# SSD chunk work: causal masking moved from the per-head decay tiles to the shared C·B product, with GpSimd elementwise steps moved to the Vector and Scalar engines

A Trainium2 kernel in Tile, reviewed for correctness before it was run.

## The reference

~~~python
import jax, jax.numpy as jnp
from jax import lax
import numpy as np
D_MODEL = 2048
BATCH = 1
SEQ = 256
DEPTH = 1
CHUNK = 64
SB_HEADS = 16
SB_HEAD_DIM = 128
SB_WIDTH = SB_HEADS * SB_HEAD_DIM
SB_BLOCK = 128
SSD_EXPAND = 2
SSD_INNER = SSD_EXPAND * D_MODEL
SSD_HEAD_DIM = 64
SSD_HEADS = SSD_INNER // SSD_HEAD_DIM
SSD_GROUPS = 8
SSD_STATE = 128
SSD_CONV = 4
SSD_XBC = SSD_INNER + 2 * SSD_GROUPS * SSD_STATE
SSD_CHUNK = CHUNK
D_FF = 5632
FFN_CONV = 3
N_GATES = 2
SPLITS = (SB_WIDTH, SB_WIDTH, SB_WIDTH, SSD_INNER, SSD_XBC, SSD_HEADS, D_MODEL, D_MODEL)
N_IN = sum(SPLITS)
EPS = 1e-6
kernel_name = "hybrid_sb_ssd_convffn_block"
def rms_norm(x, g):
    xf = x.astype(jnp.float32)
    y = xf * lax.rsqrt(jnp.mean(xf * xf, axis=-1, keepdims=True) + EPS)
    return (y * g.astype(jnp.float32)).astype(x.dtype)
def causal_dwconv(x, w, b):
    k_len = w.shape[0]
    s = x.shape[1]
    xp = jnp.pad(x, ((0, 0), (k_len - 1, 0), (0, 0)))
    y = b
    for k in range(k_len):
        y = y + xp[:, k:k + s] * w[k]
    return y
def stick_breaking_attention(q, k, v):
    b, h, s, dh = q.shape
    nb = s // SB_BLOCK
    scale = dh ** -0.5
    q_blocks = q.reshape(b, h, nb, SB_BLOCK, dh).transpose(2, 0, 1, 3, 4)
    k_pos = jnp.arange(s)
    def block(args):
        q_blk, i = args
        z = jnp.einsum('bhqd,bhkd->bhqk', q_blk, k).astype(jnp.float32) * scale
        q_pos = i * SB_BLOCK + jnp.arange(SB_BLOCK)
        mask = k_pos[None, :] < q_pos[:, None]
        log_keep = jnp.where(mask, jax.nn.log_sigmoid(-z), 0.0)
        after = lax.cumsum(log_keep, axis=3, reverse=True) - log_keep
        w = jnp.where(mask, jnp.exp(jax.nn.log_sigmoid(z) + after), 0.0)
        return jnp.einsum('bhqk,bhkd->bhqd', w.astype(v.dtype), v)
    out = lax.map(block, (q_blocks, jnp.arange(nb)))
    return out.transpose(1, 2, 0, 3, 4).reshape(b, h, s, dh)
def ssd_scan(xh, dt, a, bm, cm):
    b, s, h, p = xh.shape
    g, n = bm.shape[-2:]
    hg = h // g
    nc, l = s // SSD_CHUNK, SSD_CHUNK
    x = (xh * dt[..., None]).reshape(b, nc, l, g, hg, p)
    la = (dt * a).astype(jnp.float32).reshape(b, nc, l, g, hg).transpose(0, 3, 4, 1, 2)
    cs = jnp.cumsum(la, axis=-1)
    bm = bm.reshape(b, nc, l, g, n)
    cm = cm.reshape(b, nc, l, g, n)
    causal = jnp.tril(jnp.ones((l, l), dtype=bool))
    seg = cs[..., :, None] - cs[..., None, :]
    decay = jnp.exp(jnp.where(causal, seg, -jnp.inf))
    cb = jnp.einsum('bclgn,bcsgn->bcgls', cm, bm)
    y_diag = jnp.einsum('bcgls,bghcls,bcsghp->bclghp', cb, decay, x)
    decay_to_end = jnp.exp(cs[..., -1:] - cs)
    states = jnp.einsum('bclgn,bghcl,bclghp->bcghpn', bm, decay_to_end, x)
    chunk_decay = jnp.exp(cs[..., -1])
    def step(carry, inp):
        st, dec = inp
        return carry * dec[..., None, None] + st, carry
    init = jnp.zeros((b, g, hg, p, n), dtype=states.dtype)
    _, prev = lax.scan(step, init, (states.transpose(1, 0, 2, 3, 4, 5), chunk_decay.transpose(3, 0, 1, 2)))
    prev = prev.transpose(1, 0, 2, 3, 4, 5)
    y_off = jnp.einsum('bclgn,bcghpn,bghcl->bclghp', cm, prev, jnp.exp(cs))
    return (y_diag + y_off).reshape(b, s, h, p).astype(xh.dtype)
def setup_inputs(seed: int = 0) -> dict:
    key = jax.random.key(seed)
    ks = jax.random.split(key, 24)
    nrm = lambda k, shape, scale: jax.random.normal(k, shape, jnp.float32) * scale
    gain = lambda k, dim: 1.0 + 0.05 * jax.random.normal(k, (DEPTH, dim), jnp.float32)
    dt0 = jnp.exp(jax.random.uniform(ks[5], (DEPTH, SSD_HEADS), jnp.float32, np.log(1e-3), np.log(1e-1)))
    return {
        "x": nrm(ks[0], (BATCH, SEQ, D_MODEL), 1.0),
        "norm_mix_pre": gain(ks[1], D_MODEL),
        "w_in": nrm(ks[2], (DEPTH, D_MODEL, N_IN), D_MODEL ** -0.5),
        "ssd_conv_w": nrm(ks[3], (DEPTH, SSD_CONV, SSD_XBC), SSD_CONV ** -0.5),
        "ssd_conv_b": nrm(ks[4], (DEPTH, SSD_XBC), 0.01),
        "dt_bias": dt0 + jnp.log(-jnp.expm1(-dt0)),
        "a_log": jnp.log(jax.random.uniform(ks[6], (DEPTH, SSD_HEADS), jnp.float32, 1.0, 16.0)),
        "d_skip": gain(ks[7], SSD_HEADS),
        "ssd_norm": gain(ks[8], SSD_INNER),
        "w_sb_proj": nrm(ks[9], (DEPTH, SB_WIDTH, D_MODEL), SB_WIDTH ** -0.5),
        "w_ssd_proj": nrm(ks[10], (DEPTH, SSD_INNER, D_MODEL), SSD_INNER ** -0.5),
        "w_out": nrm(ks[11], (DEPTH, D_MODEL, D_MODEL), D_MODEL ** -0.5),
        "norm_mix_post": gain(ks[12], D_MODEL),
        "norm_ffn_pre": gain(ks[13], D_MODEL),
        "w_up": nrm(ks[14], (DEPTH, D_MODEL, 2 * D_FF), D_MODEL ** -0.5),
        "ffn_conv_w": nrm(ks[15], (DEPTH, FFN_CONV, 2 * D_FF), FFN_CONV ** -0.5),
        "ffn_conv_b": nrm(ks[16], (DEPTH, 2 * D_FF), 0.01),
        "w_down": nrm(ks[17], (DEPTH, D_FF, D_MODEL), D_FF ** -0.5),
        "norm_ffn_post": gain(ks[18], D_MODEL),
    }
def reference(x, norm_mix_pre, w_in, ssd_conv_w, ssd_conv_b, dt_bias, a_log, d_skip, ssd_norm,
              w_sb_proj, w_ssd_proj, w_out, norm_mix_post, norm_ffn_pre, w_up, ffn_conv_w,
              ffn_conv_b, w_down, norm_ffn_post):
    b, s, _ = x.shape
    cuts = list(np.cumsum(SPLITS)[:-1])
    for i in range(DEPTH):
        h = rms_norm(x, norm_mix_pre[i])
        proj = h @ w_in[i]
        q, k, v, z, xbc, dt, g_sb, g_ssd = jnp.split(proj, cuts, axis=-1)
        to_heads = lambda t: t.reshape(b, s, SB_HEADS, SB_HEAD_DIM).transpose(0, 2, 1, 3)
        o_sb = stick_breaking_attention(to_heads(q), to_heads(k), to_heads(v))
        o_sb = o_sb.transpose(0, 2, 1, 3).reshape(b, s, SB_WIDTH)
        xbc = jax.nn.silu(causal_dwconv(xbc, ssd_conv_w[i], ssd_conv_b[i]))
        xs, bm, cm = jnp.split(xbc, [SSD_INNER, SSD_INNER + SSD_GROUPS * SSD_STATE], axis=-1)
        dt = jax.nn.softplus(dt + dt_bias[i])
        a = -jnp.exp(a_log[i])
        xh = xs.reshape(b, s, SSD_HEADS, SSD_HEAD_DIM)
        y = ssd_scan(xh, dt, a,
                     bm.reshape(b, s, SSD_GROUPS, SSD_STATE),
                     cm.reshape(b, s, SSD_GROUPS, SSD_STATE))
        y = (y + xh * d_skip[i][:, None]).reshape(b, s, SSD_INNER) * jax.nn.silu(z)
        y = rms_norm(y.reshape(b, s, SSD_GROUPS, SSD_INNER // SSD_GROUPS),
                     ssd_norm[i].reshape(SSD_GROUPS, SSD_INNER // SSD_GROUPS)).reshape(b, s, SSD_INNER)
        merged = (jax.nn.sigmoid(g_sb) * (o_sb @ w_sb_proj[i])
                  + jax.nn.sigmoid(g_ssd) * (y @ w_ssd_proj[i]))
        x = x + rms_norm(merged @ w_out[i], norm_mix_post[i])
        h = rms_norm(x, norm_ffn_pre[i])
        u = causal_dwconv(h @ w_up[i], ffn_conv_w[i], ffn_conv_b[i])
        gate, val = jnp.split(u, [D_FF], axis=-1)
        f = (jax.nn.gelu(gate, approximate=True) * val) @ w_down[i]
        x = x + rms_norm(f, norm_ffn_post[i])
    return x
_drawn_inputs = setup_inputs
def setup_inputs(seed=0):
    import zlib
    import numpy as np
    out = dict(_drawn_inputs(seed))
    spreads = {}
    factors = {'ssd_conv_b': 5.898, 'ffn_conv_b': 6.889}
    for name, (base, spread) in spreads.items():
        noise = np.random.default_rng([zlib.crc32(name.encode()), seed]).standard_normal(out[name].shape)
        drawn = base * np.exp(spread * noise) if base else spread * noise
        out[name] = __import__('jax').numpy.asarray(drawn.astype(out[name].dtype))
    for name, factor in factors.items():
        out[name] = (out[name] * factor).astype(out[name].dtype)
    return out
~~~

## The kernel before

This version passed the check below.

~~~python
from contextlib import ExitStack
import numpy as np
import concourse.bass as bass
import concourse.tile as tile
from concourse import mybir
from concourse.masks import make_identity
from concourse._compat import with_exitstack
F32 = mybir.dt.float32
F32R = mybir.dt.float32r
AF = mybir.ActivationFunctionType
ALU = mybir.AluOpType
AX = mybir.AxisListType
PSUM = bass.MemoryType.PSUM
P = 128
T = 256
KT = 16
GROUPS = 8
FF_T = 44
EPS = 1e-6
SCALE = 128 ** -0.5
C_CW = 0
C_CB = C_CW + 48 * 4
C_FW = C_CB + 48
C_FB = C_FW + 88 * 3
C_N = KT + C_FB + 88
LNEXP = "natural_log_exp_and_others"
ACT_DVE = {mybir.EngineType.Activation, mybir.EngineType.DVE}
WBUFS = 5
RBUFS = 5
@with_exitstack
def block_kernel(ctx, tc, xT, xN, wts, vecs, rows, hvec, dskip, gain, out):
    nc = tc.nc
    n_units = wts.shape[0]
    const = ctx.enter_context(tc.tile_pool(name="const", bufs=1))
    wraw = ctx.enter_context(tc.tile_pool(name="wraw", bufs=RBUFS))
    wspl = ctx.enter_context(tc.tile_pool(name="wspl", bufs=WBUFS))
    slots = ctx.enter_context(tc.tile_pool(name="slots", bufs=15))
    dram = ctx.enter_context(tc.tile_pool(name="dram", bufs=1, space=bass.MemoryType.DRAM))
    pmm = ctx.enter_context(tc.tile_pool(name="pmm", bufs=4, space=PSUM))
    work = ctx.enter_context(ExitStack())
    tmp = work.enter_context(tc.tile_pool(name="tmp_a", bufs=2))
    paux = work.enter_context(tc.tile_pool(name="paux_a", bufs=4, space=PSUM))
    def slot(dtype, shape, name):
        return slots.tile([P] + shape, dtype, tag="slot", name=name)
    def act_chunk(name):
        return slot(F32R, [4, 2, T], name)
    def split(hi, lo, src):
        nc.scalar.copy(hi, src)
        nc.vector.tensor_tensor(lo, src, hi.bitcast(F32), op=ALU.subtract)
    def lnexp():
        tc.keep_in_program_order(nc.scalar.preload_act_table_set(LNEXP))
    raw_t, spl_t = {}, {}
    state = {"u": 0, "at": 0}
    def load(u, parts=1):
        raw = wraw.tile([P, 1024], F32, tag="raw", name=f"raw{u}")
        n = 1024 // parts
        for i in range(parts):
            nc.sync.dma_start(raw[:, i * n:(i + 1) * n], wts[u][:, i * n:(i + 1) * n])
        raw_t[u] = raw
    def prep(parts=1):
        v = state["u"]
        state["u"] += 1
        if v not in raw_t:
            load(v)
        raw = raw_t.pop(v)
        hi = wspl.tile([P, 1024], F32R, tag="whi", name=f"whi{v}")
        lo = wspl.tile([P, 1024], F32R, tag="wlo", name=f"wlo{v}")
        spl_t[v] = (hi, lo)
        n = 1024 // parts
        for i in range(parts):
            w = slice(i * n, (i + 1) * n)
            split(hi[:, w], lo[:, w], raw[:, w])
            yield
    def unit(ahead=WBUFS - 2):
        u = state["at"]
        state["at"] += 1
        while state["u"] <= min(u + ahead, n_units - 1):
            for _ in prep():
                pass
        return spl_t.pop(u)
    def mm_bank(name):
        return pmm.tile([P, 512], F32, tag="mm", name=name)
    def feat_tile(ps, hi, lo, c, act, k, last):
        w = slice(c * P, (c + 1) * P)
        nc.tensor.matmul(ps, hi[:, w], act[:, k % 4, :, :].rearrange("p s t -> p (s t)"), start=(k == 0), stop=last)
        nc.tensor.matmul(ps[:, :T], lo[:, w], act[:, k % 4, 0, :], start=False, stop=last, skip_group_check=True)
    def feat_mm(acts, name):
        ps = mm_bank(name)
        for k in range(KT):
            if k % 8 == 0:
                hi, lo = unit()
            feat_tile(ps, hi, lo, k % 8, acts[k // 4], k, k == KT - 1)
        return ps
    def feat_mms(acts, pss):
        for kc in range(4):
            for i, ps in enumerate(pss):
                if i % 2 == 0:
                    hi, lo = unit()
                for k in range(4):
                    feat_tile(ps, hi, lo, 4 * (i % 2) + k, acts[kc], 4 * kc + k, 4 * kc + k == KT - 1)
    def feat_sum(ps, dst):
        nc.scalar.copy(dst, ps[:, T:])
        nc.vector.tensor_tensor(dst, dst, ps[:, :T], op=ALU.add)
    def tok_mm(acts, nk, name):
        pss = [mm_bank(f"{name}_{t}") for t in range(2)]
        for k in range(nk):
            if k % 2 == 0:
                hi, lo = unit()
            w = slice(k % 2 * 512, k % 2 * 512 + 512)
            for t in range(2):
                ah, al = (acts[k // 4][:, k % 4, s, t * P:(t + 1) * P] for s in range(2))
                nc.tensor.matmul(pss[t], ah, hi[:, w], start=(k == 0), stop=False)
                nc.tensor.matmul(pss[t], ah, lo[:, w], start=False, stop=False)
                nc.tensor.matmul(pss[t], al, hi[:, w], start=False, stop=(k == nk - 1))
            if k % 4 == 3:
                pump()
        return pss
    bg = []
    def pump():
        if bg:
            try:
                next(bg[0])
            except StopIteration:
                bg.pop(0)
    def drain():
        while bg:
            pump()
    gpre = const.tile([P, KT], F32, name="gpre")
    nc.scalar.dma_start(gpre, vecs[:, 0:KT])
    vec = const.tile([P, C_N - KT], F32, name="vec")
    a_ch, x_raw = [], []
    for c in range(4):
        xr = slot(F32, [4, T], f"x{c}")
        nc.sync.dma_start(xr, xT[:, 4 * c:4 * c + 4, :])
        for u in range(2 * c, min(2 * c + 2, RBUFS)):
            load(u, 2 if u == 0 else 1)
        x_raw.append(xr)
    nc.sync.dma_start(vec, vecs[:, KT:])
    hv = const.tile([64, 2], F32, name="hv")
    nc.sync.dma_start(hv, hvec)
    with tc.manual_schedule(engines=ACT_DVE):
        lnexp()
        for c in range(4):
            ac = act_chunk(f"a{c}")
            steps = prep(2 if c == 0 else 1)
            for j in range(4):
                g = gpre[:, 4 * c + j:4 * c + j + 1]
                nc.scalar.activation(ac[:, j, 0, :], x_raw[c][:, j, :], AF.Copy, scale=g)
                nc.vector.scalar_tensor_tensor(ac[:, j, 1, :], x_raw[c][:, j, :], g, ac[:, j, 0, :].bitcast(F32), op0=ALU.mult, op1=ALU.subtract)
                if j == 3 or c == 0 and j == 1:
                    next(steps)
            for _ in prep():
                pass
            a_ch.append(ac)
            sqc = slot(F32, [4 * T], f"xsq{c}")
            xf_c = x_raw[c].rearrange("p k t -> p (k t)")
            nc.gpsimd.tensor_tensor(sqc, xf_c, xf_c, op=ALU.mult)
            if c == 0:
                xsq = sqc
            else:
                nc.gpsimd.tensor_tensor(xsq, xsq, sqc, op=ALU.add)
    for n in (512, 256):
        nc.gpsimd.tensor_tensor(xsq[:, :n], xsq[:, :n], xsq[:, n:2 * n], op=ALU.add)
    dsk = const.tile([P, 64], F32, name="dsk")
    nc.gpsimd.dma_start(dsk, dskip.partition_broadcast(P))
    ident = const.tile([P, P], F32, name="ident")
    make_identity(nc, ident)
    ones = const.tile([P, P], F32, name="ones")
    nc.gpsimd.memset(ones, 1.0)
    def tri(name, src, base, cm, step, pool=const):
        t = pool.tile([P, P], F32, name=name, bufs=1)
        nc.gpsimd.affine_select(out=t, in_=src, pattern=[[step, P]], compare_op=ALU.is_ge, fill=0.0, base=base, channel_multiplier=cm)
        return t
    m_le = tri("m_le", ones, 0, -1, 1)
    m_gt = tri("m_gt", ones, -1, 1, -1)
    w_a = tri("w_a", m_le, -64, 1, 0, tmp)
    w_b = tri("w_b", m_gt, 63, -1, 0, tmp)
    m_cen = const.tile([P, P], F32, name="m_cen")
    nc.gpsimd.tensor_tensor(m_cen, w_a, w_b, op=ALU.subtract)
    rstd_bc = const.tile([P, T], F32, name="rstd_bc")
    rstd_tok = const.tile([P, 2], F32, name="rstd_tok")
    dt_tok = const.tile([P, 2, 64], F32, name="dt_tok")
    la_tok = const.tile([P, 2, 64], F32, name="la_tok")
    cs_tok = const.tile([P, 2, 64], F32, name="cs_tok")
    dec0 = const.tile([P, 64], F32, name="dec0")
    ecs1 = const.tile([P, 64], F32, name="ecs1")
    def rsqrt_mean(dst, src, n, name):
        v = tmp.tile([P, 2], F32, tag="rs_v", name=f"{name}_v")
        q = tmp.tile([P, 2], F32, tag="rs_q", name=f"{name}_q")
        nc.vector.tensor_scalar(v, src, 1.0 / n, EPS, op0=ALU.mult, op1=ALU.add)
        nc.scalar.activation(q, v, AF.Ln)
        nc.scalar.activation(dst, q, AF.Exp, scale=-0.5)
        nc.vector.tensor_tensor(q, dst, dst, op=ALU.mult)
        nc.vector.scalar_tensor_tensor(q, q, -0.5, v, op0=ALU.mult, op1=ALU.mult)
        nc.vector.scalar_tensor_tensor(dst, q, 1.5, dst, op0=ALU.add, op1=ALU.mult)
    def tok_to_bc(dst, src, pool, tag, name):
        dg = tmp.tile([P, T], F32, tag="diag", name=f"{name}_dg", bufs=1)
        ps = pool.tile([P, 512], F32, tag=tag, name=f"{name}_ps")
        for t in range(2):
            nc.vector.tensor_scalar(dg[:, t * P:(t + 1) * P], ident, src[:, t:t + 1], None, op0=ALU.mult)
        nc.tensor.matmul(ps[:, :T], ones, dg, start=True, stop=True)
        nc.vector.tensor_copy(dst, ps[:, :T])
    cs_dram = dram.tile([64, T], F32, name="cs_dram")
    dts = slot(F32, [8, T], "dts")
    def dt_work():
        z, az, e, s, s2, p, csT = (dts[:64, n, :] for n in range(7))
        nc.vector.tensor_tensor(z, z, rstd_bc[:64, :], op=ALU.mult)
        nc.vector.tensor_scalar(z, z, hv[:, 0:1], None, op0=ALU.add)
        nc.scalar.activation(az, z, AF.Abs)
        nc.scalar.activation(e, az, AF.Exp, scale=-1.0)
        na = tmp.tile([64, 1], F32, tag="dt_na", name="dt_na", bufs=1)
        tc.keep_in_program_order(nc.scalar.activation(na, hv[:, 1:2], AF.Exp))
        nc.vector.tensor_scalar(az, e, 2.0, None, op0=ALU.add)
        nc.vector.reciprocal(az, az)
        nc.vector.tensor_tensor(s, e, az, op=ALU.mult)
        nc.vector.tensor_tensor(s2, s, s, op=ALU.mult)
        nc.vector.tensor_scalar(p, s2, 1.0 / 17, None, op0=ALU.mult)
        for j in range(7, 0, -1):
            nc.vector.scalar_tensor_tensor(p, p, 1.0 / (2 * j + 1), s2, op0=ALU.add, op1=ALU.mult)
        nc.vector.scalar_tensor_tensor(p, p, 1.0, s, op0=ALU.add, op1=ALU.mult)
        nc.vector.tensor_scalar(z, z, 0.0, None, op0=ALU.max)
        nc.vector.scalar_tensor_tensor(z, p, 2.0, z, op0=ALU.mult, op1=ALU.add)
        nc.vector.tensor_scalar(e, z, na, -1.0, op0=ALU.mult, op1=ALU.mult)
        yield
        yield
        pt = paux.tile([P, 512], F32, tag="aux", name="dt_pt")
        for t in range(2):
            nc.tensor.transpose(pt[:, t * 64:t * 64 + 64], z[:, t * P:(t + 1) * P], ident[:64, :64])
            nc.tensor.transpose(pt[:, 128 + t * 64:192 + t * 64], e[:, t * P:(t + 1) * P], ident[:64, :64])
        nc.vector.tensor_copy(dt_tok, pt[:, 0:128].rearrange("p (t h) -> p t h", t=2))
        nc.vector.tensor_copy(la_tok, pt[:, 128:256].rearrange("p (t h) -> p t h", t=2))
        yield
        pc = paux.tile([P, 512], F32, tag="aux", name="dt_pc")
        for t in range(2):
            nc.tensor.matmul(pc[:64, t * P:(t + 1) * P], la_tok[:, t, :], m_cen, start=True, stop=True)
        nc.vector.tensor_copy(csT, pc[:64, :T])
        nc.gpsimd.dma_start(cs_dram, csT)
        pd = paux.tile([P, 512], F32, tag="aux", name="dt_pd")
        for t in range(2):
            nc.tensor.matmul(pd[:, t * 64:t * 64 + 64], m_cen, la_tok[:, t, :], start=True, stop=True)
        nc.tensor.matmul(pd[:, 128:192], m_gt, la_tok[:, 0, :], start=True, stop=True)
        nc.tensor.matmul(pd[:, 192:256], m_le, la_tok[:, 1, :], start=True, stop=True)
        nc.vector.tensor_copy(cs_tok, pd[:, 0:128].rearrange("p (t h) -> p t h", t=2))
        nc.scalar.activation(dec0, pd[:, 128:192], AF.Exp)
        nc.scalar.activation(ecs1, pd[:, 192:256], AF.Exp)
    y_ch = []
    def conv_in(ps, ti):
        raw = tmp.tile([P, T], F32, tag="cv_raw", name=f"cvr{ti}", bufs=3)
        feat_sum(ps, raw)
        return raw
    def conv_silu(raw, ti, dst):
        acc = tmp.tile([P, T], F32, tag="cv_acc", name=f"cva{ti}")
        w = lambda k: vec[:, C_CW + 4 * ti + k:C_CW + 4 * ti + k + 1]
        nc.vector.tensor_tensor(raw, raw, rstd_bc, op=ALU.mult)
        nc.scalar.activation(acc, raw, AF.Identity, scale=w(3), bias=vec[:, C_CB + ti:C_CB + ti + 1])
        for j in range(1, 4):
            nc.vector.scalar_tensor_tensor(acc[:, j:], raw[:, :T - j], w(3 - j), acc[:, j:], op0=ALU.mult, op1=ALU.add)
        nc.scalar.activation(dst, acc, AF.Silu)
    def bc_in(ap, n):
        return ap.unsqueeze(2).broadcast_to([P, ap.shape[1], n])
    def ssd_work(g, xf, bf, cf, xs, csb):
        h8 = slice(8 * g, 8 * g + 8)
        sz, xd = xs[:, 0], xs[:, 1]
        xw = slot(F32, [4, 512], f"xw{g}")
        mm = slot(F32, [2, 8, P], f"mm{g}")
        v3 = lambda ap: ap.rearrange("p (h d) -> p h d", h=8)
        for t in range(2):
            px = paux.tile([P, 512], F32, tag="aux", name=f"px{g}_{t}")
            for j in range(4):
                nc.tensor.transpose(px[:, j * P:(j + 1) * P], xf[j][:, t * P:(t + 1) * P], ident)
            nc.vector.tensor_tensor(v3(xw[:, t, :]), v3(px), bc_in(dt_tok[:, t, h8], 64), op=ALU.mult)
            nc.scalar.copy(xd[:, t, :], px)
            nc.gpsimd.tensor_tensor(v3(xd[:, t, :]), v3(xd[:, t, :]), bc_in(dsk[:, h8], 64), op=ALU.mult)
        nc.gpsimd.tensor_tensor(v3(xw[:, 2, :]), v3(xw[:, 0, :]), bc_in(dec0[:, h8], 64), op=ALU.mult)
        for t in range(2):
            nc.vector.tensor_tensor(mm[:, t, :, :], csb[:, :, t * P:(t + 1) * P], bc_in(cs_tok[:, t, h8], P), op=ALU.subtract)
            nc.gpsimd.affine_select(out=mm[:, t, :, :], in_=mm[:, t, :, :], pattern=[[0, 8], [1, P]], compare_op=ALU.is_ge,
                                    fill=-30000.0, base=0, channel_multiplier=-1)
        yield
        pcb = paux.tile([P, 512], F32, tag="aux", name=f"pcb{g}")
        nc.tensor.matmul(pcb[:, 0:256], bf[:, 0:P], cf, start=True, stop=True)
        nc.tensor.matmul(pcb[:, 256:384], bf[:, P:T], cf[:, P:T], start=True, stop=True)
        nc.scalar.copy(xw[:, 3, 0:P], pcb[:, P:T])
        lnexp()
        nc.scalar.activation(mm, mm, AF.Exp)
        for t in range(2):
            cb = pcb[:, 256 * t:256 * t + P].unsqueeze(1).broadcast_to([P, 8, P])
            nc.vector.tensor_tensor(mm[:, t, :, :], mm[:, t, :, :], cb, op=ALU.mult)
        yield
        po = paux.tile([P, 512], F32, tag="aux", name=f"po{g}")
        nc.tensor.matmul(po, xw[:, 3, 0:P], xw[:, 2, :], start=True, stop=True)
        cflat = csb.rearrange("p h l -> p (h l)")
        off, gn = cflat[:, 0:512], cflat[:, 512:1024]
        nc.gpsimd.dma_start(gn, gain[g].partition_broadcast(P))
        nc.vector.tensor_tensor(v3(off), v3(po), bc_in(ecs1[:, h8], 64), op=ALU.mult)
        nc.gpsimd.tensor_tensor(xd[:, 1, :], xd[:, 1, :], off, op=ALU.add)
        yield
        for t in range(2):
            pd = paux.tile([P, 512], F32, tag="aux", name=f"pd{g}_{t}")
            for h in range(8):
                nc.tensor.matmul(pd[:, h * 64:h * 64 + 64], mm[:, t, h, :], xw[:, t, h * 64:h * 64 + 64], start=True, stop=True)
            nc.vector.tensor_tensor(xd[:, t, :], xd[:, t, :], pd, op=ALU.add)
            yield
        ss = tmp.tile([P, 2], F32, tag="ss", name=f"ss{g}")
        for t in range(2):
            nc.vector.tensor_tensor(xd[:, t, :], xd[:, t, :], sz[:, t, :], op=ALU.mult)
            nc.scalar.activation(sz[:, t, :], xd[:, t, :], AF.Square, accum_out=ss[:, t:t + 1])
        rs = tmp.tile([P, 2], F32, tag="rs", name=f"rs{g}")
        lnexp()
        rsqrt_mean(rs, ss, 512, f"rg{g}")
        for t in range(2):
            nc.vector.scalar_tensor_tensor(xd[:, t, :], xd[:, t, :], rs[:, t:t + 1], gn, op0=ALU.mult, op1=ALU.mult)
        yield
        yield
        yc = act_chunk(f"y{g}")
        for t in range(2):
            to_feat(yc, t, xd[:, t, :], paux, "aux", f"pt{g}")
        y_ch.append(yc)
    def transposed(src, pool, tag, name):
        pt = pool.tile([P, 512], F32, tag=tag, name=name)
        for j in range(4):
            nc.tensor.transpose(pt[:, j * P:(j + 1) * P], src[:, j * P:(j + 1) * P], ident)
        return pt
    def split_chunk(ch, t, pt):
        split(ch[:, :, 0, t * P:(t + 1) * P], ch[:, :, 1, t * P:(t + 1) * P], pt.rearrange("p (j l) -> p j l", j=4))
    def to_feat(ch, t, src, pool, tag, name):
        split_chunk(ch, t, transposed(src, pool, tag, f"{name}_{t}"))
    def stats_x():
        ps = paux.tile([P, 512], F32, tag="aux", name="ss_x")
        for t in range(2):
            nc.tensor.matmul(ps[:, t:t + 1], xsq[:, t * P:(t + 1) * P], ones[:, 0:1], start=True, stop=True)
        rsqrt_mean(rstd_tok, ps[:, 0:2], 2048, "rx")
    first = [mm_bank(f"ps_first{i}") for i in range(3)]
    first.append(paux.tile([P, 512], F32, tag="aux", name="ps_first3"))
    feat_mms(a_ch, first)
    feat_sum(first[0][:64, :], dts[:64, 0, :])
    first = [None] + [conv_in(first[i], i - 1) for i in range(1, 4)]
    stats_x()
    for g in range(GROUPS):
        xf = []
        for j in range(4):
            xf.append(tmp.tile([P, T], F32, tag=f"xf{j}", name=f"xf{g}_{j}", bufs=1))
            if g == 0 and j < 3:
                continue
            ps = feat_mm(a_ch, f"ps_xs{g}_{j}")
            if g == 0:
                tok_to_bc(rstd_bc, rstd_tok, paux, "aux", "rx")
                bg.append(dt_work())
                for i in range(3):
                    conv_silu(first[i + 1], i, xf[i])
            conv_silu(conv_in(ps, 4 * g + j), 4 * g + j, xf[j])
            pump()
        bcs = []
        for j in range(2):
            ps = feat_mm(a_ch, f"ps_bc{g}_{j}")
            bcs.append(tmp.tile([P, T], F32, tag=f"bc{j}", name=f"bc{g}_{j}", bufs=1))
            conv_silu(conv_in(ps, 32 + 8 * j + g), 32 + 8 * j + g, bcs[j])
            pump()
        drain()
        csb = slot(F32, [8, T], f"csb{g}")
        nc.gpsimd.dma_start(csb, cs_dram[8 * g:8 * g + 8, :].partition_broadcast(P))
        xs = slot(F32, [2, 2, 512], f"xs{g}")
        bg.append(ssd_work(g, xf, bcs[0], bcs[1], xs, csb))
        pz = tok_mm(a_ch, KT, f"ps_z{g}")
        for t in range(2):
            nc.scalar.activation(xs[:, 0, t, :], pz[t], AF.Silu, scale=rstd_tok[:, t:t + 1])
    def gate(dst, name):
        for n in range(4):
            ps = tok_mm(a_ch, KT, f"{name}{n}")
            for t in range(2):
                nc.scalar.activation(dst[t][:, n * 512:(n + 1) * 512], ps[t], AF.Sigmoid, scale=rstd_tok[:, t:t + 1])
    mrg = [slot(F32, [2048], f"mrg{t}") for t in range(2)]
    gate(mrg, "ps_gssd")
    drain()
    work.close()
    for n in range(4):
        ps = tok_mm(y_ch, 32, f"ps_ssd{n}")
        for t in range(2):
            d = mrg[t][:, n * 512:(n + 1) * 512]
            nc.vector.tensor_tensor(d, d, ps[t], op=ALU.mult)
    tmp = work.enter_context(tc.tile_pool(name="tmp_d", bufs=2))
    paux = work.enter_context(tc.tile_pool(name="paux_d", bufs=1, space=PSUM))
    nones = tmp.tile([P, P], F32, name="nones", bufs=1)
    nc.gpsimd.memset(nones, -1.0)
    ntri = tri("ntri", nones, 0, 1, -1, tmp)
    ntri_r = tmp.tile([P, P], F32R, name="ntri_r", bufs=1)
    nones_r = tmp.tile([P, P], F32R, name="nones_r", bufs=1)
    nc.vector.tensor_copy(ntri_r, ntri)
    nc.vector.tensor_copy(nones_r, nones)
    o_ch = []
    def attn_work(hg, qk, vt):
        oc = act_chunk(f"o{hg}")
        o_ch.append(oc)
        for hp in range(2):
            nm = f"{hg}_{hp}"
            za = paux.tile([P, 2, T], F32, tag="za", name=f"za{nm}")
            zb = paux.tile([P, 2, P], F32, tag="zb", name=f"zb{nm}")
            for i in range(2):
                q, k = qk[:, 0, 2 * hp + i, :], qk[:, 1, 2 * hp + i, :]
                nc.tensor.matmul(za[:, i, :], k[:, 0:P], q, start=(i == 0), stop=True, skip_group_check=True)
                nc.tensor.matmul(zb[:, i, :], k[:, P:T], q[:, P:T], start=(i == 0), stop=True, skip_group_check=True)
            flat = lambda ap: ap.rearrange("p i c -> p (i c)")
            za_f, zb_f = flat(za), flat(zb)
            lt = tmp.tile([P, 768], F32, tag="lt", name=f"lt{nm}")
            lnexp()
            nc.scalar.activation(lt[:, 0:512], za_f, AF.Abs)
            nc.scalar.activation(lt[:, 512:768], zb_f, AF.Abs)
            nc.scalar.activation(lt, lt, AF.Exp, scale=-1.0)
            nc.scalar.activation(lt, lt, AF.Ln, bias=1.0)
            sp = tmp.tile([P, 768], F32, tag="sp", name=f"sp{nm}", bufs=1)
            nc.vector.scalar_tensor_tensor(sp[:, 0:512], za_f, 0.0, lt[:, 0:512], op0=ALU.max, op1=ALU.add)
            nc.vector.scalar_tensor_tensor(sp[:, 512:768], zb_f, 0.0, lt[:, 512:768], op0=ALU.max, op1=ALU.add)
            def causal(t):
                for v in (t[:, 0:512].rearrange("p (i c) -> p i c", i=2)[:, :, 0:P], t[:, 512:768].rearrange("p (i c) -> p i c", i=2)):
                    nc.gpsimd.affine_select(out=v, in_=v, pattern=[[0, 2], [1, P]], compare_op=ALU.is_ge, fill=0.0,
                                            base=-1, channel_multiplier=-1)
            causal(sp)
            sr = tmp.tile([P, 2, 768], F32R, tag="sr", name=f"sr{nm}", bufs=1)
            split(sr[:, 0, :], sr[:, 1, :], sp)
            yield
            yield
            for s in range(2):
                nc.tensor.matmul(za_f, ntri_r, sr[:, s, 0:512], start=False, stop=True, skip_group_check=True)
                nc.tensor.matmul(zb_f, ntri_r, sr[:, s, 512:768], start=False, stop=True, skip_group_check=True)
                nc.tensor.matmul(za[:, :, P:T], nones_r, sr[:, s, 512:768].rearrange("p (i c) -> p i c", i=2), start=False, stop=True,
                                 skip_group_check=True)
            nc.scalar.activation(lt[:, 0:512], za_f, AF.Exp)
            nc.scalar.activation(lt[:, 512:768], zb_f, AF.Exp)
            causal(lt)
            yield
            yield
            po = paux.tile([P, 2, T], F32, tag="po", name=f"po_{nm}", bufs=2)
            for i in range(2):
                hs = slice((2 * hp + i) * P, (2 * hp + i + 1) * P)
                nc.tensor.matmul(po[:, i, :], vt[:, 0, hs], lt[:, i * T:(i + 1) * T], start=True, stop=True)
                nc.tensor.matmul(po[:, i, P:T], vt[:, 1, hs], lt[:, 512 + i * P:512 + (i + 1) * P], start=False, stop=True,
                                 skip_group_check=True)
            split(oc[:, 2 * hp:2 * hp + 2, 0, :], oc[:, 2 * hp:2 * hp + 2, 1, :], po)
            yield
    for hg in range(4):
        qk = slot(F32, [2, 4, T], f"qk{hg}")
        for i in range(2):
            for h in range(4):
                ps = feat_mm(a_ch, f"ps_qk{hg}_{i}_{h}")
                d = qk[:, i, h, :]
                feat_sum(ps, d)
                nc.vector.scalar_tensor_tensor(d, d, SCALE if i == 0 else 1.0, rstd_bc, op0=ALU.mult, op1=ALU.mult)
                pump()
        vt = slot(F32, [2, 512], f"v{hg}")
        pv = tok_mm(a_ch, KT, f"ps_v{hg}")
        for t in range(2):
            nc.scalar.activation(vt[:, t, :], pv[t], AF.Copy, scale=rstd_tok[:, t:t + 1])
        bg.append(attn_work(hg, qk, vt))
    gat = [slot(F32, [2048], f"gat{t}") for t in range(2)]
    gate(gat, "ps_gsb")
    drain()
    work.close()
    tmp = work.enter_context(tc.tile_pool(name="tmp_f", bufs=2))
    paux = work.enter_context(tc.tile_pool(name="paux_f", bufs=4, space=PSUM))
    m_ch = []
    def merge_work(n, mc):
        for t in range(2):
            to_feat(mc, t, gat[t][:, n * 512:(n + 1) * 512], paux, "tp", f"ptm{n}")
            yield
    for n in range(4):
        ps = tok_mm(o_ch, KT, f"ps_sb{n}")
        for t in range(2):
            d = gat[t][:, n * 512:(n + 1) * 512]
            nc.vector.tensor_tensor(d, d, ps[t], op=ALU.mult)
            nc.vector.tensor_tensor(d, d, mrg[t][:, n * 512:(n + 1) * 512], op=ALU.add)
        drain()
        m_ch.append(act_chunk(f"m{n}"))
        bg.append(merge_work(n, m_ch[n]))
    xn = [slot(F32, [2048], f"xn{t}") for t in range(2)]
    for t in range(2):
        nc.gpsimd.dma_start(xn[t], xN[t * P:(t + 1) * P, :])
    def row_bc(i, name):
        t = slot(F32, [2048], name)
        nc.gpsimd.dma_start(t, rows[i].partition_broadcast(P))
        return t
    blk = lambda n: slice(n * 512, (n + 1) * 512)
    def sum_sq(dst, src, name):
        junk = tmp.tile([P, 512], F32, tag="junk", name=name)
        nc.scalar.activation(junk, src, AF.Square, accum_out=dst)
    class PostNorm:
        def __init__(self, name):
            self.name = name
            self.ss, self.v, self.r, self.q = (tmp.tile([P, 2] + d, F32, name=f"{name}_{x}", bufs=1)
                                               for x, d in (("ss", [4]), ("v", []), ("r", []), ("q", [])))
        def add(self, n, t, src):
            sum_sq(self.ss[:, t, n:n + 1], src, f"{self.name}_j{n}{t}")
        def three(self):
            nc.vector.tensor_reduce(self.v, self.ss[:, :, 0:3], axis=AX.X, op=ALU.add)
            nc.vector.tensor_scalar(self.v, self.v, 1.0 / 2048, EPS, op0=ALU.mult, op1=ALU.add)
        def last(self):
            nc.vector.scalar_tensor_tensor(self.v, self.ss[:, :, 3], 1.0 / 2048, self.v, op0=ALU.mult, op1=ALU.add)
            nc.scalar.activation(self.q, self.v, AF.Ln)
            nc.scalar.activation(self.r, self.q, AF.Exp, scale=-0.5)
        def newton(self):
            nc.vector.tensor_tensor(self.q, self.r, self.r, op=ALU.mult)
            nc.vector.scalar_tensor_tensor(self.q, self.q, -0.5, self.v, op0=ALU.mult, op1=ALU.mult)
            nc.vector.scalar_tensor_tensor(self.r, self.q, 1.5, self.r, op0=ALU.add, op1=ALU.mult)
    gpo, gfp = row_bc(0, "gpo"), row_bc(1, "gfp")
    xg = [slot(F32, [2048], f"xg{t}") for t in range(2)]
    for t in range(2):
        nc.gpsimd.tensor_tensor(xg[t], xn[t], gfp, op=ALU.mult)
    nc.gpsimd.tensor_tensor(gfp, gfp, gpo, op=ALU.mult)
    mo = [slot(F32, [2048], f"mo{t}") for t in range(2)]
    mog = [slot(F32, [2048], f"mog{t}") for t in range(2)]
    n1 = PostNorm("n1")
    lnexp()
    for n in range(4):
        ps = tok_mm(m_ch, KT, f"ps_mo{n}")
        if n < 3:
            for t in range(2):
                n1.add(n, t, ps[t])
                nc.vector.tensor_tensor(mog[t][:, blk(n)], ps[t], gfp[:, blk(n)], op=ALU.mult)
                nc.scalar.copy(mo[t][:, blk(n)], ps[t])
                nc.gpsimd.tensor_tensor(mo[t][:, blk(n)], mo[t][:, blk(n)], gpo[:, blk(n)], op=ALU.mult)
        if n == 2:
            n1.three()
    h_ch = [act_chunk(f"h{n}") for n in range(4)]
    with tc.manual_schedule(engines=ACT_DVE):
        n1.add(3, 0, ps[0])
        n1.add(3, 1, ps[1])
        nc.vector.tensor_tensor(mog[0][:, blk(3)], ps[0], gfp[:, blk(3)], op=ALU.mult)
        n1.last()
        nc.vector.tensor_tensor(mog[1][:, blk(3)], ps[1], gfp[:, blk(3)], op=ALU.mult)
        n1.newton()
        pts = {}
        lag = 3
        for i in range(8 + lag):
            if i < 8:
                n, t = divmod(i, 2)
                d = mog[t][:, blk(n)]
                nc.vector.scalar_tensor_tensor(d, d, n1.r[:, t:t + 1], xg[t][:, blk(n)], op0=ALU.mult, op1=ALU.add)
                pts[i] = transposed(d, paux, "tp", f"pth{n}_{t}")
            if i >= lag:
                n, t = divmod(i - lag, 2)
                split_chunk(h_ch[n], t, pts.pop(i - lag))
        for t in range(2):
            nc.scalar.copy(mo[t][:, blk(3)], ps[t])
            nc.gpsimd.tensor_tensor(mo[t][:, blk(3)], mo[t][:, blk(3)], gpo[:, blk(3)], op=ALU.mult)
        while state["u"] <= state["at"] + 4:
            for _ in prep():
                pass
        n2 = PostNorm("n2")
        for n in range(4):
            for t in range(2):
                d = xn[t][:, blk(n)]
                nc.vector.scalar_tensor_tensor(d, mo[t][:, blk(n)], n1.r[:, t:t + 1], d, op0=ALU.mult, op1=ALU.add)
                n2.add(n, t, d)
            if n == 2:
                n2.three()
        n2.last()
        n2.newton()
    r2 = const.tile([P, T], F32, name="r2")
    def conv3(ps, ti, name):
        raw = tmp.tile([P, T], F32, tag=f"f_raw{name}", name=f"fr{ti}")
        acc = tmp.tile([P, T], F32, tag=f"f_acc{name}", name=f"fa{ti}")
        w = lambda k: vec[:, C_FW + 3 * ti + k:C_FW + 3 * ti + k + 1]
        feat_sum(ps, raw)
        nc.vector.tensor_tensor(raw, raw, r2, op=ALU.mult)
        nc.scalar.activation(acc, raw, AF.Identity, scale=w(2), bias=vec[:, C_FB + ti:C_FB + ti + 1])
        for j in range(1, 3):
            nc.vector.scalar_tensor_tensor(acc[:, j:], raw[:, :T - j], w(2 - j), acc[:, j:], op0=ALU.mult, op1=ALU.add)
        return acc
    f_ch = []
    x2_dram = dram.tile([2, P, 2048], F32, name="x2_dram")
    def ffn_out(j, pg, pv):
        ga = conv3(pg, j, "g")
        nc.scalar.activation(ga, ga, AF.Gelu_apprx_tanh)
        va = conv3(pv, FF_T + j, "v")
        nc.vector.tensor_tensor(va, va, ga, op=ALU.mult)
        if j % 4 == 0:
            f_ch.append(act_chunk(f"f{j // 4}"))
        split(f_ch[-1][:, j % 4, 0, :], f_ch[-1][:, j % 4, 1, :], va)
    for j in range(FF_T):
        if j == 0:
            first = [mm_bank(f"ps_f0_{i}") for i in range(2)]
            feat_mms(h_ch, first)
            continue
        pg = feat_mm(h_ch, f"ps_fg{j}")
        pv = feat_mm(h_ch, f"ps_fv{j}")
        if j == 1:
            for t in range(2):
                nc.gpsimd.dma_start(x2_dram[t], xn[t])
            tok_to_bc(r2, n2.r, paux, "tp", "r2")
            ffn_out(0, *first)
        ffn_out(j, pg, pv)
    x2 = [slot(F32, [2048], f"xe{t}") for t in range(2)]
    for t in range(2):
        nc.gpsimd.dma_start(x2[t], x2_dram[t])
    fo = [slot(F32, [2048], f"fo{t}") for t in range(2)]
    n3 = PostNorm("n3")
    lnexp()
    def gained(n, t, gfo):
        nc.vector.tensor_tensor(fo[t][:, blk(n)], ps[t], gfo, op=ALU.mult)
    for n in range(4):
        gfo = tmp.tile([P, 512], F32, tag="gfo", name=f"gfo{n}")
        nc.gpsimd.dma_start(gfo, rows[2, blk(n)].partition_broadcast(P))
        ps = tok_mm(f_ch, FF_T, f"ps_fo{n}")
        if n < 3:
            for t in range(2):
                n3.add(n, t, ps[t])
                gained(n, t, gfo)
        if n == 2:
            n3.three()
    with tc.manual_schedule(engines=ACT_DVE):
        n3.add(3, 0, ps[0])
        n3.add(3, 1, ps[1])
        gained(3, 0, gfo)
        n3.last()
        gained(3, 1, gfo)
        n3.newton()
        for n in range(4):
            for t in range(2):
                parts = 2 if n == 3 and t == 1 else 1
                for i in range(parts):
                    w = slice(n * 512 + i * 256, (n + 1) * 512 - (parts - 1 - i) * 256)
                    d = fo[t][:, w]
                    nc.vector.scalar_tensor_tensor(d, d, n3.r[:, t:t + 1], x2[t][:, w], op0=ALU.mult, op1=ALU.add)
                    (nc.sync if (n + t + i) % 2 else nc.scalar).dma_start(out[t * P:(t + 1) * P, w], d)
def _m_tiles(w):
    k, n = w.shape
    return w.reshape(k // P, P, n // P, P).transpose(2, 1, 0, 3)
def _m_units(w):
    m = _m_tiles(w)
    n, _, k, _ = m.shape
    return m.reshape(n, P, k // 8, 1024).transpose(0, 2, 1, 3)
def _joint_units(w):
    m = _m_tiles(w)
    n = m.shape[0]
    return m.reshape(n // 2, 2, P, 4, 4, P).transpose(3, 0, 2, 1, 4, 5).reshape(4, n // 2, P, 1024)
def _n_units(w):
    k, n = w.shape
    return w.reshape(k // 256, 2, P, n // 512, 512).transpose(3, 0, 2, 1, 4).reshape(n // 512, k // 256, P, 1024)
def _cols(v):
    v = v.reshape(-1, v.shape[-1])
    r, n = v.shape
    return v.reshape(r, n // P, P).transpose(2, 1, 0).reshape(P, n // P * r)
def kernel(x, norm_mix_pre, w_in, ssd_conv_w, ssd_conv_b, dt_bias, a_log, d_skip, ssd_norm,
           w_sb_proj, w_ssd_proj, w_out, norm_mix_post, norm_ffn_pre, w_up, ffn_conv_w,
           ffn_conv_b, w_down, norm_ffn_post):
    import concourse.bacc as bacc
    from concourse.bass_utils import run_bass_kernel_spmd
    arr = lambda t: np.asarray(t)[0]
    x = arr(x)
    q, k, v, z, xs, b, c, dt, g_sb, g_ssd = np.split(
        arr(w_in), [2048, 4096, 6144, 10240, 14336, 15360, 16384, 16448, 18496], axis=1)
    dt = np.concatenate([dt, np.zeros((2048, 64), dt.dtype)], axis=1)
    up = arr(w_up)
    ups = _m_units(up)
    parts = [_joint_units(np.concatenate([dt, xs[:, :3 * P]], axis=1))]
    xs, q, k, b, c = (_m_units(t) for t in (xs, q, k, b, c))
    v, z = _n_units(v), _n_units(z)
    for g in range(GROUPS):
        parts += [xs[4 * g + 3 * (g == 0):4 * g + 4], b[g], c[g], z[g]]
    parts += [_n_units(g_ssd), _n_units(arr(w_ssd_proj))]
    for h in range(4):
        parts += [q[4 * h:4 * h + 4], k[4 * h:4 * h + 4], v[h]]
    parts += [_n_units(g_sb), _n_units(arr(w_sb_proj)), _n_units(arr(w_out))]
    parts.append(_joint_units(np.concatenate([up[:, :P], up[:, FF_T * P:FF_T * P + P]], axis=1)))
    parts.append(ups.reshape(2, FF_T, 2, P, 1024)[:, 1:].transpose(1, 0, 2, 3, 4))
    parts.append(_n_units(arr(w_down)))
    wts = np.concatenate([t.reshape(-1, P, 1024) for t in parts], axis=0)
    vecs = np.concatenate([_cols(arr(t)) for t in (norm_mix_pre, ssd_conv_w, ssd_conv_b, ffn_conv_w, ffn_conv_b)], axis=1)
    arrays = {
        "xT": x.T.reshape(KT, P, T).transpose(1, 0, 2),
        "xN": x,
        "wts": wts,
        "vecs": vecs,
        "rows": np.stack([arr(norm_mix_post), arr(norm_ffn_pre), arr(norm_ffn_post)]),
        "hvec": np.stack([arr(dt_bias), arr(a_log)], axis=1),
        "dskip": arr(d_skip),
        "gain": arr(ssd_norm).reshape(GROUPS, 512),
    }
    arrays = {n: np.ascontiguousarray(a) for n, a in arrays.items()}
    nc = bacc.Bacc("TRN2", target_bir_lowering=False, num_devices=1)
    args = [nc.dram_tensor(n, a.shape, mybir.dt.from_np(a.dtype), kind="ExternalInput").ap() for n, a in arrays.items()]
    args.append(nc.dram_tensor("out_dram", (T, 2048), F32, kind="ExternalOutput").ap())
    with tile.TileContext(nc) as tc:
        block_kernel(tc, *args)
    r = run_bass_kernel_spmd(nc, [arrays], core_ids=[0])
    return r.results[0]["out_dram"].reshape(1, T, 2048)
~~~

## The change

The change takes the elementwise and masking work of `ssd_work` off GpSimd. Instead of filling the upper part of eight per-head decay matrices with -30000 before the exponential, it clamps the exponent to at most zero with a Relu and Exp pair. It then masks the single C·B matrix once with `m_le`, kept in a spare part of `xw`. The skip term, the decayed input and the off-diagonal add move to the Vector engine, and one more yield gives the longer chain time to finish behind the projection matmuls.

~~~diff
--- before.py
+++ after.py
@@ -268,33 +268,36 @@
             px = paux.tile([P, 512], F32, tag="aux", name=f"px{g}_{t}")
             for j in range(4):
                 nc.tensor.transpose(px[:, j * P:(j + 1) * P], xf[j][:, t * P:(t + 1) * P], ident)
             nc.vector.tensor_tensor(v3(xw[:, t, :]), v3(px), bc_in(dt_tok[:, t, h8], 64), op=ALU.mult)
-            nc.scalar.copy(xd[:, t, :], px)
-            nc.gpsimd.tensor_tensor(v3(xd[:, t, :]), v3(xd[:, t, :]), bc_in(dsk[:, h8], 64), op=ALU.mult)
-        nc.gpsimd.tensor_tensor(v3(xw[:, 2, :]), v3(xw[:, 0, :]), bc_in(dec0[:, h8], 64), op=ALU.mult)
-        for t in range(2):
-            nc.vector.tensor_tensor(mm[:, t, :, :], csb[:, :, t * P:(t + 1) * P], bc_in(cs_tok[:, t, h8], P), op=ALU.subtract)
-            nc.gpsimd.affine_select(out=mm[:, t, :, :], in_=mm[:, t, :, :], pattern=[[0, 8], [1, P]], compare_op=ALU.is_ge,
-                                    fill=-30000.0, base=0, channel_multiplier=-1)
-        yield
+            nc.vector.tensor_tensor(v3(xd[:, t, :]), v3(px), bc_in(dsk[:, h8], 64), op=ALU.mult)
         pcb = paux.tile([P, 512], F32, tag="aux", name=f"pcb{g}")
         nc.tensor.matmul(pcb[:, 0:256], bf[:, 0:P], cf, start=True, stop=True)
         nc.tensor.matmul(pcb[:, 256:384], bf[:, P:T], cf[:, P:T], start=True, stop=True)
+        cbm = xw[:, 3, P:3 * P]
         nc.scalar.copy(xw[:, 3, 0:P], pcb[:, P:T])
+        for t in range(2):
+            nc.vector.tensor_tensor(cbm[:, t * P:(t + 1) * P], pcb[:, 256 * t:256 * t + P], m_le, op=ALU.mult)
         lnexp()
-        nc.scalar.activation(mm, mm, AF.Exp)
-        for t in range(2):
-            cb = pcb[:, 256 * t:256 * t + P].unsqueeze(1).broadcast_to([P, 8, P])
+        for t in range(2):
+            m = mm[:, t, :, :]
+            nc.vector.tensor_tensor(m, csb[:, :, t * P:(t + 1) * P], bc_in(cs_tok[:, t, h8], P), op=ALU.subtract)
+            nc.scalar.activation(m, m, AF.Relu, scale=-1.0)
+            nc.scalar.activation(m, m, AF.Exp, scale=-1.0)
+        nc.vector.tensor_tensor(v3(xw[:, 2, :]), v3(xw[:, 0, :]), bc_in(dec0[:, h8], 64), op=ALU.mult)
+        yield
+        for t in range(2):
+            cb = cbm[:, t * P:(t + 1) * P].unsqueeze(1).broadcast_to([P, 8, P])
             nc.vector.tensor_tensor(mm[:, t, :, :], mm[:, t, :, :], cb, op=ALU.mult)
         yield
         po = paux.tile([P, 512], F32, tag="aux", name=f"po{g}")
         nc.tensor.matmul(po, xw[:, 3, 0:P], xw[:, 2, :], start=True, stop=True)
         cflat = csb.rearrange("p h l -> p (h l)")
         off, gn = cflat[:, 0:512], cflat[:, 512:1024]
         nc.gpsimd.dma_start(gn, gain[g].partition_broadcast(P))
         nc.vector.tensor_tensor(v3(off), v3(po), bc_in(ecs1[:, h8], 64), op=ALU.mult)
-        nc.gpsimd.tensor_tensor(xd[:, 1, :], xd[:, 1, :], off, op=ALU.add)
+        nc.vector.tensor_tensor(xd[:, 1, :], xd[:, 1, :], off, op=ALU.add)
+        yield
         yield
         for t in range(2):
             pd = paux.tile([P, 512], F32, tag="aux", name=f"pd{g}_{t}")
             for h in range(8):
~~~

## The check

The check is the build for the chip, then a run in the instruction-level simulator with its race detector on. The run must end, and the outputs must be finite and agree with the reference within bounds. The ways it can end:

A. it passes
B. a data race: two accesses to the same memory (SBUF, PSUM or DRAM) that nothing orders, a PSUM bank conflict among them
C. a semaphore race: a wait that different increments can meet, or an increment or clear that is not ordered with a wait and can change what the wait sees
D. deadlock or hang: instructions wait on each other for ever, whether the build finds the cycle, the simulator stops, or the run times out
E. NaN or inf turns up in an output or on the way
F. wrong values: finite, but they differ from the reference by more than the check allows
G. a read of memory that was never written or still holds another tile's data, or an access out of bounds
H. the build refuses the kernel: no space, an operand or instruction that the hardware rules do not allow, or a check of the builder such as low-precision accumulation
I. the chip stops the program with an error

## The review, before the run

**Decay and mask.** `mm[s,h,l]` is `csb[h,l] - cs_tok[s,h]`, the sum of `la` over s < p <= l. It is at most 0 for l >= s and positive below that. `AF.Relu, scale=-1.0` gives max(-seg, 0), and `AF.Exp, scale=-1.0` then gives exp(min(seg, 0)). The result lies in [0,1], so no overflow is possible for l < s, where it is exactly 1.

The zero must now come from `cbm`. `m_le` is `tri("m_le", ones, 0, -1, 1)`, which keeps l - p >= 0. That is the condition of the removed `affine_select` (`base=0, channel_multiplier=-1`, step 1). The product is 1·0 in the masked part and the old value elsewhere. A tiny positive rounding of seg on the diagonal is clamped to 0, which is harmless.

**C·B indices.** `pcb[:, 256 * t:256 * t + P]` selects 0:128 and 256:384, the two diagonal blocks, as before. The off-diagonal block 128:256 still goes to `xw[:, 3, 0:P]`. `cbm = xw[:, 3, P:3 * P]` covers columns 128:384 of a 512-wide row, so it overlaps neither that copy nor `xw[:, 2]`. Columns 384:512 are unwritten and never read.

**PSUM.** `pcb` is read by Scalar (copy) and Vector (mask). Tile orders same-bank accesses, and the old code already had Scalar and Vector both reading `px`. Each new Vector operation has only one PSUM input. The `aux` tag holds at most `px0`, `px1` and `pcb` of its 4 buffers, and `pcb` is now released earlier.

**Lifetimes of `xf` and `bc` (bufs=1).** All reads of `xf`, `bf` and `cf` now fall in the first section, at the first pump inside group g's z matmul. That precedes the next group's writes.

**`sz`.** It is written after the four pumps of `tok_mm(a_ch, KT, f"ps_z{g}")`. It is read after yield 6, in pump 7, so the write comes first in program order.

**Yield count and slots, the place deserving least trust.** The generator now has eight yields and needs nine pumps, against eight before. For g < 7 there are 4 + 4 + 2 = 10 pumps and then `drain()`, so `y{g}` is still written before the next `csb`.

For g = 7, z gives 4 pumps and the first gate matmul gives 4. `y7` therefore moves behind the first writes of `mrg0` and `mrg1`. When `mrg0` is written, the last accesses of `mm`, `xw` (pumps 5 and 6) and `csb` (the `gn` read in pump 7) are already earlier in the code.

The live slots then are 4 `a`, 7 `y` and `xs7`, which is 12. `mrg0` and `mrg1` make 14. `y7`, written while `xd` in `xs7` is still its source, makes 15. The pool has `bufs=15`, so it fits exactly and no release waits on a later instruction. The earlier peak (4 + 7 + `csb`, `xs`, `xw`, `mm` = 15) is unchanged, and the first-write order xw, xs, mm is kept.

**`csb` reuse.** `off` and the `gn` DMA overwrite `csb` after the subtracts that read it. Tile tracks this as before.

**Scalar tables.** `lnexp()` precedes the Relu and Exp. The Trainium skill's page "ScalarE: Activation LUTs" lists relu among the functions carried in every set, so no wrong table is used.

**Checked and safe.** `dsk`, `dec0` and `cs_tok` broadcasts keep their old shapes. All SBUF operands start at partition 0, so no quadrant mismatch arises. `xd`, `xw[:, 2]` and both halves of `mm` are fully written before use. In-place Scalar operations match existing patterns. No GpSimd instruction touches PSUM.

**Numerics.** All arithmetic stays in fp32. The only new rounding is from clamped values and a multiply by 0 or 1.

Chances: A 94%, B 1%, C 0.5%, D 1.5%, E 0.5%, F 1%, G 0.5%, H 0.9%, I 0.1%.

Forecast: A

## The result

The version passed the check. It also gave the right result on a Trainium2 chip.

## An earlier try

An earlier version of this change produced NaN or inf:

~~~text
NonfiniteError: dt.float32@csb0_636_set+512:[[2048, 128], [1, 128]]_acted has 211 nonfinite elements, 1.287841796875%
~~~

From that version to this one:

~~~diff
--- before.py
+++ after.py
@@ -181,7 +181,7 @@
     rstd_tok = const.tile([P, 2], F32, name="rstd_tok")
     dt_tok = const.tile([P, 2, 64], F32, name="dt_tok")
     la_tok = const.tile([P, 2, 64], F32, name="la_tok")
-    ncs_tok = const.tile([P, 2, 64], F32, name="ncs_tok")
+    cs_tok = const.tile([P, 2, 64], F32, name="cs_tok")
     dec0 = const.tile([P, 64], F32, name="dec0")
     ecs1 = const.tile([P, 64], F32, name="ecs1")
     def rsqrt_mean(dst, src, n, name):
@@ -240,7 +240,7 @@
             nc.tensor.matmul(pd[:, t * 64:t * 64 + 64], m_cen, la_tok[:, t, :], start=True, stop=True)
         nc.tensor.matmul(pd[:, 128:192], m_gt, la_tok[:, 0, :], start=True, stop=True)
         nc.tensor.matmul(pd[:, 192:256], m_le, la_tok[:, 1, :], start=True, stop=True)
-        nc.vector.tensor_scalar(ncs_tok, pd[:, 0:128].rearrange("p (t h) -> p t h", t=2), -1.0, None, op0=ALU.mult)
+        nc.vector.tensor_copy(cs_tok, pd[:, 0:128].rearrange("p (t h) -> p t h", t=2))
         nc.scalar.activation(dec0, pd[:, 128:192], AF.Exp)
         nc.scalar.activation(ecs1, pd[:, 192:256], AF.Exp)
     y_ch = []
@@ -279,13 +279,15 @@
             nc.vector.tensor_tensor(cbm[:, t * P:(t + 1) * P], pcb[:, 256 * t:256 * t + P], m_le, op=ALU.mult)
         lnexp()
         for t in range(2):
-            for h in range(8):
-                nc.scalar.activation(mm[:, t, h, :], csb[:, h, t * P:(t + 1) * P], AF.Exp, bias=ncs_tok[:, t, 8 * g + h:8 * g + h + 1])
+            m = mm[:, t, :, :]
+            nc.vector.tensor_tensor(m, csb[:, :, t * P:(t + 1) * P], bc_in(cs_tok[:, t, h8], P), op=ALU.subtract)
+            nc.scalar.activation(m, m, AF.Relu, scale=-1.0)
+            nc.scalar.activation(m, m, AF.Exp, scale=-1.0)
         nc.vector.tensor_tensor(v3(xw[:, 2, :]), v3(xw[:, 0, :]), bc_in(dec0[:, h8], 64), op=ALU.mult)
         yield
         for t in range(2):
             cb = cbm[:, t * P:(t + 1) * P].unsqueeze(1).broadcast_to([P, 8, P])
-            nc.vector.scalar_tensor_tensor(mm[:, t, :, :], mm[:, t, :, :], 1.0, cb, op0=ALU.min, op1=ALU.mult)
+            nc.vector.tensor_tensor(mm[:, t, :, :], mm[:, t, :, :], cb, op=ALU.mult)
         yield
         po = paux.tile([P, 512], F32, tag="aux", name=f"po{g}")
         nc.tensor.matmul(po, xw[:, 3, 0:P], xw[:, 2, :], start=True, stop=True)
~~~

## Which parts matter

Each of these was run through the same check:

- the change without its part at lines 272 to 279 (from `nc.scalar.copy(xd[:, t, :], px)`) of the kernel before: passed the check
- the change without its part at lines 283 to 287 (from `nc.scalar.copy(xw[:, 3, 0:P], pcb[:, P:T])`) of the kernel before: read memory that it had not written, or went out of bounds ("RuntimeError: Attempt to read data for sbuf tensor xw0_677 (id: 118) accessed memory that's uninitialized")
- the change without its part at lines 296 to 296 (from `nc.gpsimd.tensor_tensor(xd[:, 1, :], xd[:, 1, :], off, op=ALU.add)`) of the kernel before: passed the check

## Why

**The exponent.** `mm` holds `csb` minus `cs_tok`, the sum of `la` between s and l. It is at most zero up to rounding for l >= s and positive for l < s. The reference draws `a_log` as the log of values between 1 and 16, and the sum runs over up to 127 positions. That positive sum can pass the fp32 limit of the exponential, about 88.7, as the earlier try below shows.

`nc.scalar.activation(m, m, AF.Relu, scale=-1.0)` makes max(-seg, 0). `nc.scalar.activation(m, m, AF.Exp, scale=-1.0)` then receives an argument of at most 0, so its result stays within [0, 1].

**The earlier try decides this point.** It ran Exp straight on `csb[:, h, t * P:(t + 1) * P]` with a bias from `ncs_tok` and clamped only later, with `op0=ALU.min`. The error names an `_acted` result over `csb0` with 128 columns. On 128 partitions that is 16384 elements, and 211 of them are 1.2878%, as printed. So the Exp output itself held inf. The later minimum would have turned inf into 1, but the check stops at the value on the way. Of the changes between the two tries, the clamp before the nonlinear step is the one that bounds the argument of Exp. This is read from the code; the clamp was not run alone.

**The mask.** For l < s the factor is exactly 1, so the zero must come from elsewhere. It comes from `nc.vector.tensor_tensor(cbm[:, t * P:(t + 1) * P], pcb[:, 256 * t:256 * t + P], m_le, op=ALU.mult)`. `m_le` keeps column minus partition >= 0, the same region as the removed `affine_select`. Using `m_gt`, or multiplying by unmasked `pcb`, would give finite wrong values (not run).

**Space in `xw`.** Row 3 has 512 columns: 0:128 is the off-diagonal block and 128:384 is `cbm`. They are disjoint, and columns 384:512 are never read.

**The parts depend on each other.** The first part removes the old writers of `xw[:, 2, :]` and `mm`; the second adds the new ones. With the second part left out, the run stopped on an uninitialised read of `xw0`. In that variant the only unwritten part of `xw` that is read is row 2, by `nc.tensor.matmul(po, xw[:, 3, 0:P], xw[:, 2, :], start=True, stop=True)`. `mm` also has no earlier writer there, but the message does not name it.

With the first part left out the run passed: the old fill of `mm` is overwritten by the new subtract, and row 2 is computed twice. With the third part left out it passed too, so neither the Vector add nor the extra yield is needed to pass the check.

**Pumps and slots.** The generator has eight yields and takes nine pumps. For g < 7 there are 4 + 4 + 2 pumps and then `drain()`. For g = 7, eight pumps come before the first writes of `mrg0` and `mrg1`, and `y7` is first written in the ninth. By then `mm`, `xw` and `csb` have had their last accesses. Live slots are 4 `a`, 7 `y`, `xs7`, two `mrg` and `y7`: 15 of `bufs=15`. One more long-lived tile at that point would make a write wait for a release (not run).

**Not settled.** Between the two tries the sixteen small Exp calls per group, the sign of the stored sums and the place of the clamp changed together. The final version without only its Relu was not run. Nothing shown gives the speed.

## On a chip

The version gave the right result on a Trainium2 chip, so nothing stays open for that run. The Scalar copy and the Vector multiply both read `pcb`, and the Trainium skill's page "PSUM — Partial Sum Buffer" says overlapping reads by two engines in one bank and quadrant raise an error and return wrong data. Tile orders accesses to one bank, the check counts a PSUM bank conflict as a data race, and neither the check nor the chip run showed one.

## The review in hindsight

The review was right. The deciding step was its first paragraph: it noted that the sum is positive for l < s, and that Relu and Exp with scale -1.0 give "exp(min(seg, 0))", so "no overflow is possible for l < s". This is exactly where the earlier try failed.

It then asked where the zero now comes from and matched `m_le` to the removed `affine_select`, which closes that route to wrong values. It also checked that "`xw[:, 2]` and both halves of `mm` are fully written before use", which is what the run with the second part left out violates.

The pump count was worked out with numbers, including the shift of `y7` behind the `mrg` writes, and ended in an exact fit of 15 slots. The passing runs agree with it. It did not put a size on the positive exponents, but the clamp makes that size irrelevant.

## What to carry to other kernels

When a mask moves from before an exponential to after it, check the exponential's own output over the region that will be discarded. A later minimum does not help when the check looks at values on the way, and inf multiplied by zero is NaN in any case. Then find the line that now supplies the zero, and match its index condition to the removed one. When writers of a tile move between parts of a change, list each tile's first writer and first reader again.
